# Interleaving the two expert-table passes of the PEER stage, with recycled on-chip slots for the activations

A Trainium2 kernel in Tile, reviewed for correctness before it was run.

## The reference

~~~python
import math
import jax, jax.numpy as jnp
from jax import lax
import numpy as np
D_MODEL = 1024
BATCH = 1
SEQ = 512
DEPTH = 1
RMS_EPS = 1e-6
NEG_INF = -1e30
S5_WIDTH = D_MODEL // 2
S5_GROUP = 16
S5_GROUPS = S5_WIDTH // S5_GROUP
S5_STATE = 64
N_Q_HEADS = 16
N_KV_HEADS = 4
HEAD_DIM = 64
Q_PER_KV = N_Q_HEADS // N_KV_HEADS
WINDOW = 128
ATTN_BLOCK = 128
N_BUCKETS = 32
MAX_DISTANCE = 128
PEER_HEADS = 8
PEER_KEY_DIM = 128
N_SUB_KEYS = 128
N_EXPERTS = N_SUB_KEYS * N_SUB_KEYS
PEER_TOPK = 16
PEER_TOKEN_BLOCK = 128
Q_WIDTH = N_Q_HEADS * HEAD_DIM
KV_WIDTH = N_KV_HEADS * HEAD_DIM
GATE_WIDTH = 2 * D_MODEL
IN_WIDTH = S5_WIDTH + Q_WIDTH + 2 * KV_WIDTH + GATE_WIDTH
kernel_name = "hybrid_s5_swa_peer_block"
def rms_norm(x, g):
    xf = x.astype(jnp.float32)
    r = lax.rsqrt(jnp.mean(xf * xf, axis=-1, keepdims=True) + RMS_EPS)
    return (xf * r).astype(x.dtype) * g
def _complex_scan_combine(c1, c2):
    a1r, a1i, b1r, b1i = c1
    a2r, a2i, b2r, b2i = c2
    ar = a2r * a1r - a2i * a1i
    ai = a2r * a1i + a2i * a1r
    br = a2r * b1r - a2i * b1i + b2r
    bi = a2r * b1i + a2i * b1r + b2i
    return (ar, ai, br, bi)
def s5_mixer(u, lam_re, lam_im, log_step, b_re, b_im, c_re, c_im, d_skip, w_glu):
    bsz, seq, _ = u.shape
    f32 = jnp.float32
    uf = u.astype(f32).reshape(bsz, seq, S5_GROUPS, S5_GROUP)
    lr, li = lam_re.astype(f32), lam_im.astype(f32)
    step = jnp.exp(log_step.astype(f32))[:, None]
    mag = jnp.exp(lr * step)
    abar_re = mag * jnp.cos(li * step)
    abar_im = mag * jnp.sin(li * step)
    den = lr * lr + li * li
    nr, ni = abar_re - 1.0, abar_im
    coef_re = ((nr * lr + ni * li) / den)[..., None]
    coef_im = ((ni * lr - nr * li) / den)[..., None]
    br, bi = b_re.astype(f32), b_im.astype(f32)
    bbar_re = coef_re * br - coef_im * bi
    bbar_im = coef_re * bi + coef_im * br
    bu_re = jnp.einsum('blgc,gpc->blgp', uf, bbar_re)
    bu_im = jnp.einsum('blgc,gpc->blgp', uf, bbar_im)
    a_re = jnp.broadcast_to(abar_re, bu_re.shape)
    a_im = jnp.broadcast_to(abar_im, bu_im.shape)
    _, _, h_re, h_im = lax.associative_scan(
        _complex_scan_combine, (a_re, a_im, bu_re, bu_im), axis=1)
    y = (jnp.einsum('blgp,gcp->blgc', h_re, c_re.astype(f32))
         - jnp.einsum('blgp,gcp->blgc', h_im, c_im.astype(f32))
         + d_skip.astype(f32) * uf)
    y = jax.nn.gelu(y.reshape(bsz, seq, S5_WIDTH), approximate=False).astype(u.dtype)
    ab = y @ w_glu
    a, b = jnp.split(ab, 2, axis=-1)
    return a * jax.nn.sigmoid(b)
def t5_bucket(dist):
    max_exact = N_BUCKETS // 2
    d_f = jnp.maximum(dist, 1).astype(jnp.float32)
    large = max_exact + (jnp.log(d_f / max_exact) / math.log(MAX_DISTANCE / max_exact)
                         * (N_BUCKETS - max_exact)).astype(jnp.int32)
    large = jnp.minimum(large, N_BUCKETS - 1)
    return jnp.where(dist < max_exact, dist, large)
def sliding_window_attention(q, k, v, q_norm_g, k_norm_g, rel_bias_table, sinks):
    bsz, seq, _ = q.shape
    nb = seq // ATTN_BLOCK
    q = rms_norm(q.reshape(bsz, seq, N_KV_HEADS, Q_PER_KV, HEAD_DIM), q_norm_g)
    k = rms_norm(k.reshape(bsz, seq, N_KV_HEADS, HEAD_DIM), k_norm_g)
    v = v.reshape(bsz, seq, N_KV_HEADS, HEAD_DIM)
    qb = q.reshape(bsz, nb, ATTN_BLOCK, N_KV_HEADS, Q_PER_KV, HEAD_DIM)
    def band(t):
        pad = jnp.pad(t, ((0, 0), (ATTN_BLOCK, 0), (0, 0), (0, 0)))
        prev = pad[:, :seq].reshape(bsz, nb, ATTN_BLOCK, N_KV_HEADS, HEAD_DIM)
        cur = t.reshape(bsz, nb, ATTN_BLOCK, N_KV_HEADS, HEAD_DIM)
        return jnp.concatenate([prev, cur], axis=2)
    kb, vb = band(k), band(v)
    scale = HEAD_DIM ** -0.5
    scores = jnp.einsum('bnqkgd,bnskd->bnkgqs', qb, kb).astype(jnp.float32) * scale
    qi = jnp.arange(ATTN_BLOCK)[:, None]
    si = jnp.arange(2 * ATTN_BLOCK)[None, :]
    dist = ATTN_BLOCK + qi - si
    band_ok = (dist >= 0) & (dist < WINDOW)
    bias = rel_bias_table.astype(jnp.float32)[t5_bucket(jnp.maximum(dist, 0))]
    bias = bias.transpose(2, 0, 1).reshape(N_KV_HEADS, Q_PER_KV, ATTN_BLOCK, 2 * ATTN_BLOCK)
    blk = jnp.arange(nb)[:, None, None]
    key_ok = (blk - 1) * ATTN_BLOCK + si[None] >= 0
    valid = (band_ok[None] & key_ok)[None, :, None, None]
    scores = jnp.where(valid, scores + bias, NEG_INF)
    sink = sinks.astype(jnp.float32).reshape(1, 1, N_KV_HEADS, Q_PER_KV, 1, 1)
    m = jnp.maximum(jnp.max(scores, axis=-1, keepdims=True), sink)
    p = jnp.exp(scores - m)
    p = p / (jnp.sum(p, axis=-1, keepdims=True) + jnp.exp(sink - m))
    out = jnp.einsum('bnkgqs,bnskd->bnqkgd', p.astype(vb.dtype), vb)
    return out.reshape(bsz, seq, Q_WIDTH)
def peer_mixer(xn, w_query, sub_keys, u_tab, v_tab):
    bsz, seq, d = xn.shape
    t = bsz * seq
    xt = xn.reshape(t, d)
    q = (xt @ w_query).reshape(t, PEER_HEADS, 2, PEER_KEY_DIM // 2)
    s = jnp.einsum('thkd,hknd->thkn', q, sub_keys).astype(jnp.float32)
    vals, idx = lax.top_k(s, PEER_TOPK)
    cand = (vals[:, :, 0, :, None] + vals[:, :, 1, None, :]).reshape(t, PEER_HEADS, PEER_TOPK * PEER_TOPK)
    best, pos = lax.top_k(cand, PEER_TOPK)
    i1 = jnp.take_along_axis(idx[:, :, 0], pos // PEER_TOPK, axis=-1)
    i2 = jnp.take_along_axis(idx[:, :, 1], pos % PEER_TOPK, axis=-1)
    expert = (i1 * N_SUB_KEYS + i2).reshape(t, PEER_HEADS * PEER_TOPK)
    gate = jax.nn.softmax(best, axis=-1).reshape(t, PEER_HEADS * PEER_TOPK)
    def block_fn(args):
        xb, eb, gb = args
        a = jnp.einsum('cd,ced->ce', xb, u_tab[eb]).astype(jnp.float32)
        w = (gb * jax.nn.gelu(a, approximate=False)).astype(xb.dtype)
        return jnp.einsum('ce,ced->cd', w, v_tab[eb])
    nblk = t // PEER_TOKEN_BLOCK
    out = lax.map(block_fn, (xt.reshape(nblk, PEER_TOKEN_BLOCK, d),
                             expert.reshape(nblk, PEER_TOKEN_BLOCK, -1),
                             gate.reshape(nblk, PEER_TOKEN_BLOCK, -1)))
    return out.reshape(bsz, seq, d)
def setup_inputs(seed: int = 0) -> dict:
    key = jax.random.key(seed)
    ks = jax.random.split(key, 26)
    f32 = jnp.float32
    L, D, G, P, C = DEPTH, D_MODEL, S5_GROUPS, S5_STATE, S5_GROUP
    nrm = lambda k, shape, s: jax.random.normal(k, shape, f32) * s
    inp = {}
    inp['x'] = nrm(ks[0], (BATCH, SEQ, D), 1.0)
    inp['ln1_g'] = 1.0 + nrm(ks[1], (L, D), 0.02)
    inp['w_in'] = nrm(ks[2], (L, D, IN_WIDTH), D ** -0.5)
    inp['b_gate'] = nrm(ks[3], (L, GATE_WIDTH), 0.02)
    inp['s5_lambda_re'] = -0.5 + nrm(ks[4], (L, G, P), 0.01)
    inp['s5_lambda_im'] = jnp.pi * jnp.arange(P, dtype=f32) + nrm(ks[5], (L, G, P), 0.01)
    inp['s5_log_step'] = jax.random.uniform(ks[6], (L, G), f32, math.log(1e-3), math.log(1e-1))
    inp['s5_b_re'] = nrm(ks[7], (L, G, P, C), (2 * C) ** -0.5)
    inp['s5_b_im'] = nrm(ks[8], (L, G, P, C), (2 * C) ** -0.5)
    inp['s5_c_re'] = nrm(ks[9], (L, G, C, P), P ** -0.5)
    inp['s5_c_im'] = nrm(ks[10], (L, G, C, P), P ** -0.5)
    inp['s5_d'] = nrm(ks[11], (L, G, C), 1.0)
    inp['s5_w_glu'] = nrm(ks[12], (L, S5_WIDTH, 2 * S5_WIDTH), S5_WIDTH ** -0.5)
    inp['w_s5_branch'] = nrm(ks[13], (L, S5_WIDTH, D), S5_WIDTH ** -0.5)
    inp['q_norm_g'] = 1.0 + nrm(ks[14], (L, HEAD_DIM), 0.02)
    inp['k_norm_g'] = 1.0 + nrm(ks[15], (L, HEAD_DIM), 0.02)
    inp['rel_bias_table'] = nrm(ks[16], (N_BUCKETS, N_Q_HEADS), 0.1)
    inp['attn_sinks'] = nrm(ks[17], (L, N_Q_HEADS), 0.5)
    inp['w_attn_branch'] = nrm(ks[18], (L, Q_WIDTH, D), Q_WIDTH ** -0.5)
    inp['w_out'] = nrm(ks[19], (L, D, D), D ** -0.5)
    inp['ln2_g'] = 1.0 + nrm(ks[20], (L, D), 0.02)
    inp['peer_w_query'] = nrm(ks[21], (L, D, PEER_HEADS * PEER_KEY_DIM), D ** -0.5)
    inp['peer_sub_keys'] = nrm(ks[22], (L, PEER_HEADS, 2, N_SUB_KEYS, PEER_KEY_DIM // 2), (PEER_KEY_DIM // 2) ** -0.5)
    inp['peer_u'] = nrm(ks[23], (L, N_EXPERTS, D), D ** -0.5)
    inp['peer_v'] = nrm(ks[24], (L, N_EXPERTS, D), D ** -0.5)
    return inp
def reference(x, ln1_g, w_in, b_gate, s5_lambda_re, s5_lambda_im, s5_log_step,
              s5_b_re, s5_b_im, s5_c_re, s5_c_im, s5_d, s5_w_glu, w_s5_branch,
              q_norm_g, k_norm_g, rel_bias_table, attn_sinks, w_attn_branch, w_out,
              ln2_g, peer_w_query, peer_sub_keys, peer_u, peer_v):
    splits = [S5_WIDTH, S5_WIDTH + Q_WIDTH, S5_WIDTH + Q_WIDTH + KV_WIDTH,
              S5_WIDTH + Q_WIDTH + 2 * KV_WIDTH]
    h = x
    for layer in range(DEPTH):
        xn = rms_norm(h, ln1_g[layer])
        proj = xn @ w_in[layer]
        u_s5, q, k, v, gate_logits = jnp.split(proj, splits, axis=-1)
        gates = jax.nn.sigmoid(gate_logits + b_gate[layer])
        g_s5, g_attn = jnp.split(gates, 2, axis=-1)
        y_s5 = s5_mixer(u_s5, s5_lambda_re[layer], s5_lambda_im[layer], s5_log_step[layer],
                        s5_b_re[layer], s5_b_im[layer], s5_c_re[layer], s5_c_im[layer],
                        s5_d[layer], s5_w_glu[layer]) @ w_s5_branch[layer]
        y_attn = sliding_window_attention(q, k, v, q_norm_g[layer], k_norm_g[layer],
                                          rel_bias_table, attn_sinks[layer]) @ w_attn_branch[layer]
        h = h + (g_s5 * y_s5 + g_attn * y_attn) @ w_out[layer]
        xn2 = rms_norm(h, ln2_g[layer])
        h = h + peer_mixer(xn2, peer_w_query[layer], peer_sub_keys[layer],
                           peer_u[layer], peer_v[layer])
    return h
_drawn_inputs = setup_inputs
def setup_inputs(seed=0):
    import zlib
    import numpy as np
    out = dict(_drawn_inputs(seed))
    spreads = {}
    factors = {'ln1_g': 8.0,
     'b_gate': 8.0,
     's5_lambda_re': 8.0,
     's5_lambda_im': 3.413,
     's5_log_step': 3.449,
     's5_b_re': 4.704,
     's5_b_im': 4.792,
     's5_c_re': 4.737,
     's5_c_im': 4.688,
     'q_norm_g': 8.0,
     'k_norm_g': 8.0,
     'rel_bias_table': 6.806,
     'attn_sinks': 8.0,
     'ln2_g': 8.0,
     'peer_w_query': 3.824,
     'peer_sub_keys': 3.831,
     'peer_u': 4.241,
     'peer_v': 3.823}
    for name, (base, spread) in spreads.items():
        noise = np.random.default_rng([zlib.crc32(name.encode()), seed]).standard_normal(out[name].shape)
        drawn = base * np.exp(spread * noise) if base else spread * noise
        out[name] = __import__('jax').numpy.asarray(drawn.astype(out[name].dtype))
    for name, factor in factors.items():
        out[name] = (out[name] * factor).astype(out[name].dtype)
    return out
~~~

## The kernel before

This version passed the check below.

Parts that the change does not touch are left out, as marked.

~~~python
import math
from contextlib import ExitStack
import numpy as np
import concourse.bass as bass
import concourse.tile as tile
from concourse import mybir
from concourse.masks import make_identity
F32 = mybir.dt.float32
F32R = mybir.dt.float32r
F16 = mybir.dt.float16
I32 = mybir.dt.int32
U32 = mybir.dt.uint32
AF = mybir.ActivationFunctionType
ALU = mybir.AluOpType
AX = mybir.AxisListType
T = 512
D = 1024
NT = T // 128
KD = D // 128
EPS = 1e-6
NEG = -1e30
def r32(ap):
    return ap.bitcast(F32)
def run_some(gen, credit, add):
    credit += add
    while credit > 0:
        c = next(gen, None)
        if c is None:
            return 0.0
        credit -= c
    return credit
def weave(main, total, other, cost):
    credit = 0.0
    for c in main:
        yield c
        credit += c * cost / total
        while credit > 0:
            c2 = next(other, None)
            if c2 is None:
                credit = -1e9
                break
# ... lines 42 to 44 left out
class Builder:
    RATE_A, RATE_S, RATE_V, RATE_G = 2.0, 1.2, 1.28, 6.0
    G0, S5C, G1, RATE_Q = 0, 70.0, 8.0, 3.0
    DEEP = 3
    AHEAD = 3
    NT0, NT1, KEY = 2, 2, 3
    ROWS = 2
    LAG = 1
    RATE_H, RATE_T, END = 5.5, 6.0, 2
    POOL_U, POOL_R = 2, (0,)
    RES, WB, SOLO = (15, 7), (3, 3), 2.0
# ... lines 56 to 60 left out
    def nm(self, s):
        self.n += 1
        return f"{s}_{self.n}"
    def split(self, hi, lo, src, half=False):
        if half:
            self.nc.scalar.activation(hi, src, AF.Copy, scale=0.5)
            self.nc.vector.scalar_tensor_tensor(lo, src, 0.5, r32(hi), op0=ALU.mult, op1=ALU.subtract)
        else:
            self.nc.scalar.copy(hi, src)
            self.nc.vector.tensor_sub(lo, src, r32(hi))
# ... lines 71 to 75 left out
    def rsqrt(self, pool, ms, n, newton=1):
        nc = self.nc
        s = pool.tile([128, n], F32, tag="rs_s", name=self.nm("rs_s"))
        y = pool.tile([128, n], F32, tag="rs_y", name=self.nm("rs_y"))
        t = pool.tile([128, n], F32, tag="rs_t", name=self.nm("rs_t"))
        nc.scalar.sqrt(s, ms)
        nc.vector.reciprocal(y, s)
        for _ in range(newton):
# ... lines 84 to 86 left out
            nc.vector.tensor_mul(y, y, t)
        return y
    def unit(self, *loads):
        nc = self.nc
        raw = self.wb.tile([128, D], F32, tag="raw", name=self.nm("raw"), bufs=self.WB[0])
        for view, src in loads:
            nc.sync.dma_start(out=view(raw), in_=src)
        self.units += 1
        return self.unit_split(raw, self.units >= 0 and self.units % self.POOL_U in self.POOL_R)
    def unit_split(self, raw, pool_lo=False):
        hi = self.wb.tile([128, D], F32R, tag="hi", name=self.nm("hi"), bufs=self.WB[1])
        lo = self.wb.tile([128, D], F32R, tag="lo", name=self.nm("lo"), bufs=self.WB[1])
        self.nc.scalar.copy(hi, raw)
        (self.nc.gpsimd if pool_lo else self.nc.vector).tensor_sub(lo, raw, r32(hi))
        return hi, lo
    def unit_cols(self, w, c0, cols):
        n = D // cols
        src = w[:, c0:c0 + cols].rearrange("(k p) c -> p k c", p=128)
        view = lambda t: t.rearrange("p (k c) -> p k c", c=cols)
        assert src.shape[1] == n
        return [view(t) for t in self.unit((view, src))]
    def norm(self, pool, xts):
        nc = self.nc
        n = len(xts)
        ss = pool.tile([128, n], F32, tag="n_ss", name=self.nm("n_ss"))
        for i, xt in enumerate(xts):
            sq = pool.tile([128, D], F32, tag=f"n_sq{i % 2}", name=self.nm("n_sq"), bufs=1)
            if i % 2:
                nc.vector.scalar_tensor_tensor(sq, xt, 1.0, xt, op0=ALU.mult, op1=ALU.mult, accum_out=ss[:, i:i + 1])
            else:
                nc.scalar.activation(sq, xt, AF.Square, accum_out=ss[:, i:i + 1])
        nc.vector.tensor_scalar(ss, ss, 1.0 / D, EPS, op0=ALU.mult, op1=ALU.add)
        r = self.rsqrt(pool, ss, n)
        for i, xt in enumerate(xts):
            if i % 2:
                nc.scalar.activation(xt, xt, AF.Copy, scale=r[:, i:i + 1])
            else:
                nc.vector.tensor_scalar(xt, xt, r[:, i:i + 1], None, op0=ALU.mult)
    def norm_T(self, xts, gT, hi, lo, j0):
        nc = self.nc
        n = len(xts)
        cols = slice(j0 * 128, (j0 + n) * 128)
        for k in range(KD):
            ps = self.ptr.tile([128, n * 128], F32, tag="tr", name=self.nm("ntr"))
# ... lines 131 to 135 left out
    def rms_rows(self, pool, xts, r):
        nc = self.nc
        n = len(xts)
        ss = pool.tile([128, n], F32, name="x_ss")
        for j, xt in enumerate(xts):
            sq = pool.tile([128, D], F32, tag="x_sq", name=self.nm("x_sq"), bufs=2)
            if j % 2:
                nc.vector.scalar_tensor_tensor(sq, xt, 1.0, xt, op0=ALU.mult, op1=ALU.mult, accum_out=ss[:, j:j + 1])
            else:
                nc.scalar.activation(sq, xt, AF.Square, accum_out=ss[:, j:j + 1])
        nc.vector.tensor_scalar(ss, ss, 1.0 / D, EPS, op0=ALU.mult, op1=ALU.add)
        nc.vector.tensor_copy(r, self.rsqrt(pool, ss, n))
    def x_part(self, i, g1, xh, xl):
        nc = self.nc
        raw = self.wb.tile([128, 2, T], F32, tag="raw", name=self.nm("xraw"), bufs=self.WB[0])
        src = self.i["xT"][:, 2 * i:2 * i + 2, :]
        if i == 0:
            for c in range(2):
                nc.sync.dma_start(out=raw[:, c], in_=src[:, c])
        else:
            nc.sync.dma_start(out=raw, in_=src)
        def split(c):
            k = 2 * i + c
            g = g1[:, k:k + 1]
            nc.scalar.activation(xh[:, k, :], raw[:, c, :], AF.Copy, scale=g)
            nc.vector.scalar_tensor_tensor(xl[:, k, :], raw[:, c, :], g, r32(xh[:, k, :]), op0=ALU.mult, op1=ALU.subtract)
        return split
    def poly(self, p, r, coefs):
        nc = self.nc
# ... lines 165 to 167 left out
    def round_(self, out, x, scale):
# ... lines 169 to 172 left out
        nc.vector.tensor_scalar(out, out, -magic, None, op0=ALU.add)
    def reduce_(self, r, x, k, parts, tmp):
        nc = self.nc
        src = x
        for c in parts:
            nc.vector.scalar_tensor_tensor(r, k, -c, src, op0=ALU.mult, op1=ALU.add)
            src = r
    def exp_(self, pool, x, tag):
        nc = self.nc
        mk = lambda s, dt=F32: pool.tile([128, 16], dt, tag=f"x_{s}", name=self.nm(f"x_{s}"))
        out = pool.tile([128, 16], F32, tag=tag, name=self.nm(tag))
# ... lines 184 to 192 left out
        nc.vector.tensor_mul(out, p, ki.bitcast(F32))
        return out
    def sincos_(self, pool, x):
        nc = self.nc
        mk = lambda s: pool.tile([128, 16], F32, tag=f"sc_{s}", name=self.nm(f"sc_{s}"))
# ... lines 198 to 225 left out
        nc.vector.tensor_sub(cs, cs, t)
        return sn, cs
    def cmul(self, pool, outr, outi, ar, ai, br, bi, shape, tag, eng=None):
        eng = eng or self.nc.vector
        sl = tuple(slice(None) for _ in shape)
        t1 = pool.tile(shape, F32, tag=f"cm1{tag}", name=self.nm("cm1"))
        t2 = pool.tile(shape, F32, tag=f"cm2{tag}", name=self.nm("cm2"))
        t3 = pool.tile(shape, F32, tag=f"cm3{tag}", name=self.nm("cm3"))
        t4 = pool.tile(shape, F32, tag=f"cm4{tag}", name=self.nm("cm4"))
# ... lines 235 to 237 left out
        eng.tensor_mul(t4, ai, br)
        for o in (outr if isinstance(outr, list) else [(outr, sl)]):
            eng.tensor_sub(o[0], t1[o[1]], t2[o[1]])
        for o in (outi if isinstance(outi, list) else [(outi, sl)]):
            eng.tensor_add(o[0], t3[o[1]], t4[o[1]])
    def s5_params(self, P, tp, res):
        nc, I = self.nc, self.i
        t16 = lambda s: P.tile([128, 16], F32, name=self.nm(s))
# ... lines 246 to 249 left out
        b_re, b_im, c_re, c_im = (P.tile([128, 16, 16], F32, name=self.nm("bc")) for _ in range(4))
# ... lines 251 to 255 left out
        a1 = tp.tile([128, 16], F32, name="ang1")
# ... lines 257 to 314 left out
        co, si = (P.tile([128, 16, 128], F32, name=n) for n in ("co", "si"))
# ... lines 316 to 318 left out
        for zr, zi in turns:
            b = lambda a: a[:, :, None].to_broadcast([128, 16, m])
            step = 16 if m < 16 else 256 // m
            for g in range(0, 16, step):
                G = slice(g, g + step)
# ... lines 324 to 326 left out
        f_re = P.tile([128, 16, 5, 2, 16], F32, name="f_re")
        f_im = P.tile([128, 16, 5, 2, 16], F32, name="f_im")
        el = [P.tile([128, 16, 128], F32, name=f"el{i}") for i in range(2)]
        tt = P.tile([128, 16, 128], F32, name="tt")
        i4 = tp.tile([128, 32], F32, name="i4")
# ... lines 332 to 337 left out
        w_re = tp.tile([128, 8, 4, 2, 16], F32, name="w_re")
        w_im = tp.tile([128, 8, 4, 2, 16], F32, name="w_im")
        bb_re, bb_im = tp.tile(sh, F32, name="bb_re"), tp.tile(sh, F32, name="bb_im")
        for t in (w_re, w_im):
            nc.gpsimd.memset(t, 0.0)
        for gh in range(2):
            G = slice(8 * gh, 8 * gh + 8)
# ... lines 345 to 356 left out
            for g0 in range(0, 8, 4):
                GG = slice(8 * gh + g0, 8 * gh + g0 + 4)
                for src, dst in ((w_re, el[0]), (w_im, el[1])):
                    ps = self.ptr.tile([128, 4, 128], F32, tag="tr", name=self.nm("wtr"))
# ... lines 361 to 363 left out
                ps = self.ptr.tile([128, 4, 128], F32, tag="tr", name=self.nm("kps"))
                wr = [tp.tile([128, 4, 4, 32], F32, tag=f"wrep{i}", name=self.nm("wrep")) for i in range(2)]
# ... lines 366 to 372 left out
                di = tp.tile([128, 4, 32], F32, tag="di", name=self.nm("di"))
# ... lines 374 to 381 left out
    def s5_mix(self, pool, S, up, yg):
        nc = self.nc
        for k in range(4):
            g0 = 4 * k
            G = slice(g0, g0 + 4)
            mk = lambda n: pool.tile([128, 4, 128], F32, tag=f"m_{n}", name=self.nm(f"m_{n}"))
            pe = []
            for i in range(2):
                ps = self.pmm.tile([128, 4, 128], F32, tag="mm", name=self.nm("eps"))
# ... lines 391 to 416 left out
            py = self.pmm.tile([128, 4, 128], F32, tag="mm", name=self.nm("yps"))
# ... lines 418 to 426 left out
    def proj_u(self, xh, xl, up):
        nc = self.nc
        for kk in range(4):
            wh, wl = self.unit_cols(self.i["w_in"], kk * 128, 128)
            ps = self.psc.tile([128, T], F32, tag="sc", name=self.nm("ups"))
            for k in range(KD):
                self.mm3(ps, wh[:, k, :], wl[:, k, :], xh[:, k, :], xl[:, k, :], k == 0, k == KD - 1)
            ut = self.ep.tile([128, T], F32, tag="e2", name=self.nm("ut"), bufs=1)
# ... lines 435 to 441 left out
    def proj_tok(self, xh, xl, c0, evac, x_part=None):
        ps = [self.pmm.tile([128, 512], F32, tag="mm", name=self.nm("tps")) for _ in range(NT)]
# ... lines 444 to 458 left out
    def proj_kv(self, xh, xl, kv, pool, before):
        nc = self.nc
        ss = pool.tile([128, NT * 4], F32, name="k_ss")
        def ev(j, ps):
            r = self.rx[:, j:j + 1]
            nc.scalar.activation(kv[:, :, j, :], ps.rearrange("p (w c) -> p w c", w=2), AF.Copy, scale=r)
            sq = self.ep.tile([128, 512], F32, tag="e2", name=self.nm("sq"), bufs=1)
# ... lines 466 to 473 left out
    def proj_q(self, xh, xl, ssq, qd, pool):
        nc = self.nc
        ep = self.ep
        for g in range(2):
            def ev_q(j, ps, g=g):
                qt = ep.tile([128, 512], F32, tag="e1", name=self.nm("qt"))
                sq = ep.tile([128, 512], F32, tag="e2", name=self.nm("sq"), bufs=1)
# ... lines 481 to 487 left out
        rms = pool.tile([128, NT * 16], F32, name="rms")
        nc.vector.tensor_scalar(rms, ssq.rearrange("p a b -> p (a b)"), 1.0 / 64, EPS, op0=ALU.mult, op1=ALU.add)
        self.rq = self.rsqrt(pool, rms, NT * 16).rearrange("p (a b) -> p a b", b=16)
    def proj_gates(self, xh, xl, bg, gd):
        nc = self.nc
        for m in range(16):
            wh, wl = self.unit_cols(self.i["w_in"], 2048 + m * 128, 128)
            ps = self.gpsum[0].tile([128, T], F32, tag=self.gpsum[1], name=self.nm("gps"))
            for k in range(KD):
                self.mm3(ps, wh[:, k, :], wl[:, k, :], xh[:, k, :], xl[:, k, :], k == 0, k == KD - 1)
            g = self.ep.tile([128, T], F32, tag="e1", name=self.nm("gt"))
# ... lines 499 to 502 left out
    def kv_prep(self, kv, kH, kL, vH, vL, gk):
        nc = self.nc
        for pr in range(2):
            ps = self.ptr.tile([128, T], F32, tag="tr", name=self.nm("ktr"))
# ... lines 507 to 517 left out
    def attn_q(self, pool, n, qd, gq):
        nc = self.nc
        q = pool.tile([128, D], F32, tag="a_q", name=self.nm("a_q"), bufs=1)
        nc.sync.dma_start(out=q, in_=qd[n])
        qs = pool.tile([128, 16, 128], F32R, tag="a_qs", name=self.nm("a_qs"))
        for g in range(2):
            ps = self.ptr.tile([128, 4, 128], F32, tag="tr", name=self.nm("qtr"))
# ... lines 525 to 535 left out
    def attn_scores(self, pool, n, kvh, qs, rq, bias, sink, kH, kL):
        nc = self.nc
        T_ = lambda sh, tag: pool.tile(sh, F32, tag=tag, name=self.nm(tag), bufs=4)
        w = 128 if n == 0 else 256
        k0 = 0 if n == 0 else (n - 1) * 128
        H = slice(4 * kvh, 4 * kvh + 4)
        sc = T_([128, 4, 256], "a_sc")[:, :, :w]
        for i in range(4):
            h = 4 * kvh + i
            if i % 2 == 0:
                ps = self.psc.tile([128, 2, 256], F32, tag="sc", name=self.nm("scp"))
# ... lines 547 to 562 left out
    def attn_pv(self, pool, n, kvh, sc, vH, vL, aH, aL, psum):
# ... lines 564 to 566 left out
        po = psum[0].tile([128, 4, 128], F32, tag=psum[1], name=self.nm("pvo"))
        half, v = divmod(kvh, 2)
        for kk in range(nk):
            ps = self.ptr.tile([128, 4, 128], F32, tag="tr", name=self.nm("ptr"))
            for i in range(4):
                nc.tensor.transpose(ps[:, i, :], sc[:, i, kk * 128:kk * 128 + 128], self.ident)
            ph = pool.tile([128, 4, 128], F32R, tag="a_ph", name=self.nm("a_ph"))
            pl = pool.tile([128, 4, 128], F32R, tag="a_pl", name=self.nm("a_pl"))
# ... lines 575 to 581 left out
    def bias_table(self, pool, dp):
        nc, I = self.nc, self.i
        tab = pool.tile([32, 16], F32, name="rb_t")
        oh = pool.tile([32, 384], F32, name="rb_o")
        mk = pool.tile([16, 384], F32, name="rb_m")
# ... lines 587 to 589 left out
        ps = self.ptr.tile([16, 384], F32, tag="tr", name="rb_p")
        nc.tensor.matmul(ps, tab, oh, start=True, stop=True)
        nc.vector.tensor_add(mk, mk, ps)
        bd = dp.tile([16, 128, 384], F32, name="bias_d")
        nc.scalar.dma_start(out=bd, in_=mk[:, None, :].to_broadcast([16, 128, 384]))
        return bass.AP(tensor=bd.tensor, offset=bd.offset + 127, ap=[[383, 128], [128 * 384, 16], [1, 256]])
    def glu(self, pool, yg, zH, zL):
        nc = self.nc
        yh = pool.tile([128, 4, T], F32R, name="yg_h")
        yl = pool.tile([128, 4, T], F32R, name="yg_l")
# ... lines 600 to 602 left out
        for c in range(4):
# ... lines 604 to 608 left out
            for part in (1, 0):
                p = self.pmm.tile([128, T], F32, tag="mm", name=self.nm("glp"))
# ... lines 611 to 613 left out
            sg = self.ep.tile([128, T], F32, tag="e1", name=self.nm("sg"))
            nc.scalar.activation(sg, ps[0], AF.Tanh, scale=0.5)
            z = self.ep.tile([128, T], F32, tag="e2", name=self.nm("z"), bufs=1)
# ... lines 617 to 621 left out
    def s5_branch(self, zH, zL, gd, sd):
        nc = self.nc
        for blk in range(4):
            wh, wl = self.unit_cols(self.i["w_s5b"], blk * 256, 256)
            for cc in range(2):
                m = 2 * blk + cc
                c = slice(cc * 128, cc * 128 + 128)
                ps = self.pmm.tile([128, T], F32, tag="mm", name=self.nm("sbp"))
                for k in range(4):
                    self.mm3(ps, wh[:, k, c], wl[:, k, c], zH[:, k, :], zL[:, k, :], k == 0, k == 3)
                g = self.ep.tile([128, T], F32, tag="e3", name=self.nm("gl"), bufs=1)
                nc.scalar.dma_start(out=g, in_=gd[m])
                o = self.ep.tile([128, T], F32, tag="e1", name=self.nm("sbo"))
# ... lines 635 to 637 left out
    def attn_branch(self, pool, half, aH, aL, gd, sd, mH, mL, psum):
# ... lines 639 to 642 left out
        for m in range(8):
# ... lines 644 to 646 left out
            mk = lambda n: pool.tile([128, 256], F32, tag=n, name=self.nm(n))
# ... lines 648 to 650 left out
            ps = psum[0].tile([128, T], F32, tag=psum[1], name=self.nm("abp"))[:, 0:256]
# ... lines 652 to 657 left out
    def x_rows(self, pool, j0):
        h = [pool.tile([128, D], F32, tag=f"h{j}", name=self.nm("h")) for j in range(2)]
# ... lines 660 to 662 left out
    def out_proj(self, mH, mL, h):
        nc = self.nc
        po = [[self.pmm.tile([128, 512], F32, tag="mm", name=self.nm("ops")) for _ in range(2)] for _ in range(2)]
# ... lines 666 to 673 left out
    def pool(self, es, name, **kw):
        return es.enter_context(self.tc.tile_pool(name=name, bufs=kw.pop("bufs", 1), **kw))
    def front(self, hd, ah, ys):
        tc, nc, I, L = self.tc, self.nc, self.i, self.pool
        R = "right"
        dp = self.dp
        qd = dp.tile([NT, 128, D], F32, name="q_d")
        gd = dp.tile([16, 128, T], F32, name="g_d")
        sd = dp.tile([8, 128, T], F32, name="s_d")
# ... lines 683 to 686 left out
        ssq = kp.tile([128, NT, 16], F32, name="ssq")
        small = {}
        for n, c in (("g1", KD), ("b_gate", 16), ("gq", 1), ("gk", 1)):
            small[n] = kp.tile([128, c], F32, name=n + "_s")
            (nc.sync if n == "g1" else nc.scalar).dma_start(out=small[n], in_=I[n])
        sink = kp.tile([128, 16], F32, name="sink")
# ... lines 693 to 696 left out
        yg = L(ys, "yp", side=R).tile([128, 4, 4, 128], F32, name="yg")
        xs = ys.enter_context(ExitStack())
        xp = L(xs, "xp", side=R)
        xh = xp.tile([128, KD, T], F32R, name="xh")
        xl = xp.tile([128, KD, T], F32R, name="xl")
        self.rb = xp.tile([128, T], F32, name="rb")
        vs = xs.enter_context(ExitStack())
        kv = L(vs, "kvp", side=R).tile([128, 2, NT, 256], F32, name="kv")
        with ExitStack() as ss:
            sp = L(ss, "s5p")
            up = sp.tile([128, 16, 128], F32, name="up")
            self.rx = kp.tile([128, NT], F32, name="rx")
            rb = self.rb
            def rows():
                with tc.tile_pool(name="np", bufs=1, side=R) as np_:
                    xts = [np_.tile([128, D], F32, name=f"n_x{j}") for j in range(NT)]
# ... lines 713 to 715 left out
                    ps = self.ptr.tile([128, T], F32, tag="tr", name="rb_ps")
                    for j in range(NT):
                        rr = np_.tile([128, 128], F32, tag="rr", name=self.nm("rr"), bufs=2)
# ... lines 719 to 732 left out
            with tc.tile_pool(name="tp", bufs=1, side=R) as tp:
                bias_src = self.bias_table(tp, dp)
                S = {}
                for _ in weave(proj(), 82.0 + 5.2 * self.G0, self.s5_params(sp, tp, S), self.S5C):
                    pass
            with tc.tile_pool(name="smp", bufs=1, side=R) as smp:
# ... lines 739 to 742 left out
        bias = a2.tile([128, 16, 256], F32, name="bias")
        nc.scalar.dma_start(out=bias, in_=bias_src)
        kH = a2.tile([128, 4, T], F32R, name="kH")
        kL = a2.tile([128, 4, T], F32R, name="kL")
        vH = a2.tile([128, NT, 256], F32R, name="vH")
        vL = a2.tile([128, NT, 256], F32R, name="vL")
# ... lines 749 to 753 left out
        def scores(n, kvh):
            if n not in qs:
                qs[n] = self.attn_q(a3, n, qd, gq)
            wait.append((n, kvh, self.attn_scores(a3, n, kvh, qs[n], self.rq, bias, sink, kH, kL)))
        units = [(n, kvh) for n in range(NT) for kvh in range(4)]
        for u in units[:self.DEEP]:
# ... lines 760 to 764 left out
        aH = ap.tile([128, 8, T], F32R, name="aH")
        aL = ap.tile([128, 8, T], F32R, name="aL")
        zs = ExitStack()
        zp = L(zs, "zp", side=R)
        zH = zp.tile([128, 4, T], F32R, name="zH")
        zL = zp.tile([128, 4, T], F32R, name="zL")
# ... lines 771 to 774 left out
        def fill2():
            zs.close()
            mp = L(ms0, "mp0", side=R)
            m0.extend(mp.tile([128, 8, 256], F32R, name=n) for n in ("m0H", "m0L"))
            h0.extend(self.x_rows(mp, 0))
            with tc.tile_pool(name="bp0", bufs=2, side=R) as bp:
# ... lines 781 to 795 left out
        for u in units[self.DEEP:]:
            scores(*u)
            more(pvs)
            self.attn_pv(a3, *wait.pop(0), vH, vL, aH, aL, (self.pmm, "mm"))
            pvs += 1
            more(pvs)
# ... lines 802 to 805 left out
        self.units = -1000
        while wait:
            self.attn_pv(a3, *wait.pop(0), vH, vL, aH, aL, (self.psc, "sc"))
            state[1] = run_some(second, state[1], self.RATE_T)
        for _ in second:
# ... lines 811 to 814 left out
    def sub_keys(self, pool, tmp):
        nc = self.nc
        kh = pool.tile([128, 8, 256], F32R, name="keys_h")
        kl = pool.tile([128, 8, 256], F32R, name="keys_l")
        for g in range(2):
            G = slice(4 * g, 4 * g + 4)
            raw = tmp.tile([128, D], F32, tag="n_sq0", name=self.nm("keys"), bufs=1)
# ... lines 822 to 828 left out
    def query(self, pool, half, xh, xl, keys, S):
# ... lines 830 to 832 left out
        def scores(h, qh, ql):
            ps = self.pmm.tile([128, 2, 256], F32, tag="mm", name=self.nm("sps"))
# ... lines 835 to 840 left out
        for h in range(8):
            wh, wl = self.unit_cols(self.i["w_query"], h * 128, 128)
            ps = self.psc.tile([128, T], F32, tag="sc", name=self.nm("qps"))[:, 0:256]
# ... lines 844 to 847 left out
            qh = pool.tile([128, 256], F32R, tag="qh", name=self.nm("qh"), bufs=2)
            ql = pool.tile([128, 256], F32R, tag="ql", name=self.nm("ql"), bufs=2)
# ... lines 850 to 853 left out
    def top16(self, pool, lists, n):
        nc = self.nc
        s2 = [pool.tile([128, n], F32, tag=f"t_s2_{n}", name=self.nm("t_s2"), bufs=4) for _ in lists]
# ... lines 857 to 866 left out
    def rank_tables(self, pool):
        nc = self.nc
        self.rank = pool.tile([128, 16, 128], F16, name="rank")
        nc.gpsimd.iota(self.rank, pattern=[[1, 16], [0, 128]], base=0, channel_multiplier=0, allow_small_or_imprecise_dtypes=True)
        self.begin = pool.tile([128, 8, 128], F16, name="begin")
        self.length = pool.tile([128, 8, 128], F16, name="length")
# ... lines 873 to 878 left out
    def topk(self, pool, S, i12, gate):
        nc = self.nc
        mk = lambda sh, n, dt=F32, **kw: pool.tile(sh, dt, tag=f"t_{n}", name=self.nm(f"t_{n}"), **kw)
# ... lines 882 to 947 left out
    def gate_matrix(self, pool, i12, gate, Gd, tile_no, cost=1.25):
        nc = self.nc
        mk = lambda sh, n, dt=F32, **kw: pool.tile(sh, dt, tag=f"g_{n}", name=self.nm(f"g_{n}"), **kw)
        fl = lambda a: a.rearrange("p a b -> p (a b)")
        ps = self.ptr.tile([128, 4, 128], F32, tag="tr", name=self.nm("gtr"))
# ... lines 953 to 956 left out
        nc.scalar.copy(iT, ps[:, 0:2, :])
        gs = mk([128, 128], "gs")
        gf = mk([128, 128], "gf")
        gh = mk([128, 128], "gh", F16)
        gl = mk([128, 128], "gl", F16)
        nc.vector.tensor_scalar(gs, ps[:, 2, :], 4096.0, None, op0=ALU.mult)
        nc.vector.tensor_copy(gh, gs)
        nc.vector.tensor_copy(gf, gh)
        nc.vector.tensor_sub(gl, gs, gf)
        yield 1.0
        TS, TB = self.TS, 8
        for t0 in range(0, 128, TS):
            st = mk([128, 128, TS], "st", bufs=2)
            for t1 in range(t0, t0 + TS, TB):
# ... lines 971 to 980 left out
                for ta in range(0, TB, 4):
                    pg = self.pmm.tile([128, 4, 128], F32, tag="mm", name=self.nm("pg"))
# ... lines 983 to 989 left out
    def table_load(self, u):
        raw = self.wb.tile([128, D], F32, tag="raw", name=self.nm("t_raw"), bufs=self.WB[0])
        if u < 128:
            self.nc.sync.dma_start(out=raw.rearrange("p (k e) -> p k e", e=128), in_=self.i["peer_uT"][u])
        else:
            self.nc.sync.dma_start(out=raw, in_=self.i["peer_v"][(u - 128) * 128:(u - 127) * 128, :])
        return raw
    def a_mm(self, hl, xh, xl, dst):
        nc = self.nc
        nt = xh.shape[-1]
        hi, lo = (t.rearrange("p (k e) -> p k e", e=128) for t in hl)
        ps = self.psc.tile([128, T], F32, tag="sc", name=self.nm("pa"))[:, 0:nt]
        for k in range(KD):
            self.mm3(ps, hi[:, k, :], lo[:, k, :], xh[:, k, :], xl[:, k, :], k == 0, k == KD - 1)
        nc.scalar.activation(dst, ps, AF.Gelu)
    def g_load(self, pool, b, Gd):
        g = pool.tile([128, Gd.shape[0], self.GB, self.TS], F32, tag="v_g", name=self.nm("v_g"), bufs=2)
        self.nc.sync.dma_start(out=g, in_=Gd[:, :, b:b + self.GB, :].rearrange("g p b t -> p g b t"))
        return g
    def w_prep(self, pool, a, g):
        nc = self.nc
        w = pool.tile(list(a.shape), F32, tag="v_w", name=self.nm("v_w"), bufs=2)
        wh = pool.tile(list(a.shape), F32R, tag="v_wh", name=self.nm("v_wh"), bufs=3)
        wl = pool.tile(list(a.shape), F32R, tag="v_wl", name=self.nm("v_wl"), bufs=3)
        sp = lambda t: t.rearrange("p (g t) -> p g t", t=self.TS)
        nc.vector.tensor_mul(sp(w), sp(a), g)
        self.split(wh, wl, w)
        return wh, wl
    def v_mm(self, hl, w, po, first, last):
        mm = self.nc.tensor.matmul
        (hi, lo), (wh, wl) = hl, w
        for j in range(len(po)):
            c = slice(j * 128, j * 128 + 128)
            hs = [slice(0, 512), slice(512, 1024)]
            for i in range(2):
                mm(po[j][i], wh[:, c], hi[:, hs[i]], start=first, stop=False)
                mm(po[j][i], wh[:, c], lo[:, hs[i]], start=False, stop=False)
            for i in range(2):
                mm(po[j][i], wl[:, c], hi[:, hs[i]], start=False, stop=last)
    def sparse_tile(self, pool, rows_pool, xrow, ef, gate, hd, out):
        nc = self.nc
        fl = lambda a: a.rearrange("p a b -> p (a b)")
        ei = pool.tile([128, 128], I32, name="sp_ei")
        nc.vector.tensor_copy(ei, fl(ef))
        av = pool.tile([128, 128], F32, name="sp_a")
        acc = pool.tile([128, D], F32, name="sp_acc")
        nc.scalar.dma_start(out=acc, in_=hd)
        GS, AHEAD = 32, self.AHEAD
        us, vs = ([(n, s) for s in range(128)] for n in ("peer_u", "peer_v"))
        rows, us = us[:GS], us[GS:]
        while vs:
            group, vs = vs[:GS], vs[GS:]
            rows, us = rows + us[:self.LAG], us[self.LAG:]
            rows.append(("gelu", group[0][1]))
            for v in group:
                rows.append(v)
                if us and us[0][1] < group[-1][1] + 1 + GS:
                    rows.append(us.pop(0))
        kinds, rows = rows, [r for r in rows if r[0] != "gelu"]
        got = {}
        def gather(k):
            if k < len(rows):
                n, s = rows[k]
                got[k] = rows_pool.tile([128, D], F32, tag="sp_row", name=self.nm("sp_row"), bufs=AHEAD + 1)
# ... lines 1054 to 1059 left out
        for n, s in kinds:
# ... lines 1061 to 1065 left out
            gather(k + AHEAD)
            r = got.pop(k)
            k += 1
            if n == "peer_u":
                nc.vector.scalar_tensor_tensor(r, r, 1.0, xrow, op0=ALU.mult, op1=ALU.mult, accum_out=av[:, s:s + 1])
            else:
                nc.vector.scalar_tensor_tensor(acc, r, av[:, s:s + 1], acc, op0=ALU.mult, op1=ALU.add)
            yield 1.2
        nc.sync.dma_start(out=out, in_=acc)
    def run(self, out):
        tc, nc, I, L = self.tc, self.nc, self.i, self.pool
        PS = bass.MemoryType.PSUM
        ET = mybir.EngineType
        NB, DT = 128, T - 128
        with ExitStack() as fs:
            dp = L(fs, "dp2", space=bass.MemoryType.DRAM)
            hd = dp.tile([NT, 128, D], F32, name="h_d")
            self.TS, self.GB = 16, 8
            Gd = dp.tile([DT // self.TS, 128, NB, self.TS], F32, name="G_d")
            Ad = dp.tile([NB, 128, DT], F32, name="A_d")
            self.dp = dp
            self.wb = L(fs, "wb")
            self.psc = L(fs, "psc", bufs=2, space=PS)
            gs = fs.enter_context(ExitStack())
            self.ptr = L(gs, "ptr", bufs=2, space=PS)
            self.pmm = L(gs, "pmm", bufs=4, space=PS)
            with ExitStack() as ys:
                aH, aL, gd, sd, m0, h0, ms0 = self.front(hd, ys, ys)
                sq = L(fs, "spq")
                xrow = sq.tile([128, D], F32, name="xrow")
                ef0 = sq.tile([128, 8, 16], F32, name="ef0")
                gate0 = sq.tile([128, 8, 16], F32, name="gate0")
                xp = L(fs, "xp2")
                xh, xl = (xp.tile([128, KD, T], F32R, name=n) for n in ("x2h", "x2l"))
                ms = fs.enter_context(ExitStack())
                mp = L(ms, "mp")
                m1 = [mp.tile([128, 8, 256], F32R, name=n) for n in ("m1H", "m1L")]
                np_ = L(ms, "np2", bufs=1)
                g2 = np_.tile([128, KD], F32, name="g2")
# ... lines 1105 to 1114 left out
                with tc.tile_pool(name="bp", bufs=2, side="right") as bp:
                    for m, _ in enumerate(self.attn_branch(bp, 1, aH, aL, gd, sd, *m1, (self.psc, "sc"))):
                        if m == self.NT0:
                            self.norm_T(h0, g2, xh, xl, 0)
                        if m == self.KEY:
                            keys = self.sub_keys(qp, np_)
            Sa = L(fs, "Sa", side="right")
            Sb = L(fs, "Sb", side="right")
            rs = fs.enter_context(ExitStack())
            tp = L(rs, "tkp", side="right")
            self.rank_tables(tp)
            mkS = lambda pool, j: pool.tile([128, 8, 2, 128], F32, tag="S", name=f"S{j}", bufs=2)
            S = [mkS((Sa, Sa, Sb, Sb)[j], j) for j in range(NT)]
            for _ in self.out_proj(*m1, h1):
                pass
            rest_half(h1, 1)
            for m, _ in enumerate(self.query(qp, 0, xh, xl, keys, S)):
                if m == self.NT1:
                    self.norm_T(h1, g2, xh, xl, 2)
            N1, N2 = self.RES
            free = []
            gp = []
            self.ready = self.done = False
            fl = lambda a: a.rearrange("p a b -> p (a b)")
            def early():
                before = None
                for j in range(NT):
                    i12 = tp.tile([128, 2, 128], F32, tag="i12", name=self.nm("i12"), bufs=2)
                    if j == 0:
                        gate = gate0
                    else:
                        gate = tp.tile([128, 8, 16], F32, tag="gate", name=self.nm("gate"), bufs=2)
                    work = self.topk(tp, S[j], i12, gate)
                    yield from weave(work, 31.0, before, 23.0) if before else work
                    if j == 0:
                        nc.vector.scalar_tensor_tensor(fl(ef0), i12[:, 0], 128.0, i12[:, 1], op0=ALU.mult, op1=ALU.add)
                    self.ready = True
                    more = (Sa, Sa, Sb, Sb)[j].tile([128, 2048], F32, tag="S", name=f"A_mid{j}", bufs=2)
                    free.extend(more[:, n * DT:n * DT + DT] for n in range(2048 // DT))
                    if j:
                        before = self.gate_matrix(gp[0], i12, gate, Gd, j - 1, 1.25 if j < NT - 1 else self.SOLO)
                yield from before
                self.done = True
            bg, t_bg, t_sp = early(), 0.0, 0.0
            for _ in self.query(qp, 1, xh, xl, keys, S[2:]):
                t_bg = run_some(bg, t_bg, self.RATE_Q)
            ms.close()
            rows = L(fs, "rows")
            A1 = L(fs, "ares1").tile([128, N1, DT], F32, name="A_first")
            free[:0] = [A1[:, n, :] for n in range(N1)]
            sparse = self.sparse_tile(sq, rows, xrow, ef0, gate0, hd[0], out[0])
            self.units = -1000
            gp.append(L(rs, "gmp", side="right"))
            raws, parts, ws, gg, as_ = {}, {}, {}, {}, {}
            A2 = po = vp = None
            with tc.manual_schedule(engines={ET.DVE, ET.Pool}):
                for u in range(-4, 2 * NB):
                    if u + 4 < 2 * NB:
                        raws[u + 4] = self.table_load(u + 4)
                    if u + 2 >= 0 and u + 2 < 2 * NB:
                        parts[u + 2] = self.unit_split(raws.pop(u + 2))
                    if vp:
                        b = u + 8 - NB
                        if 0 <= b < NB and b % self.GB == 0:
                            gg[b] = self.g_load(vp, b, Gd)
                        b = u + 4 - NB
                        if 0 <= b < NB and b not in as_:
                            as_[b] = vp.tile([128, DT], F32, tag="v_a", name=self.nm("v_a"), bufs=4)
                            nc.sync.dma_start(out=as_[b], in_=Ad[b])
                        b = u + 2 - NB
                        if 0 <= b < NB:
                            ws[b] = self.w_prep(vp, as_.pop(b), gg[b - b % self.GB][:, :, b % self.GB, :])
                    if u < 0:
                        continue
                    if u < NB:
                        kept = bool(free)
                        dst = free.pop(0) if kept else self.wb.tile([128, DT], F32, tag="u_g", name=self.nm("u_g"), bufs=2)
                        self.a_mm(parts.pop(u), xh[:, :, 128:], xl[:, :, 128:], dst)
                        if kept:
                            as_[u] = dst
                        else:
                            nc.scalar.dma_start(out=Ad[u], in_=dst)
                        t_bg = run_some(bg, t_bg, self.RATE_A)
                        if u >= 4 and self.ready:
                            t_sp = run_some(sparse, t_sp, self.RATE_S)
                        if u == NB - 10:
                            for _ in bg:
                                pass
                        if A2 is None and self.done:
                            rs.close()
                            gs.close()
                            pv = L(fs, "pv", space=PS)
                            po = [[pv.tile([128, 512], F32, name=f"po{j}{i}") for i in range(2)] for j in range(DT // 128)]
                            A2 = L(fs, "ares2", side="right").tile([128, N2, DT], F32, name="A_last")
                            free.extend(A2[:, n, :] for n in range(N2))
                            vp = L(fs, "vp", side="right")
                    else:
                        b = u - NB
                        if b == NB - self.END:
                            for _ in sparse:
                                pass
                        if b == NB - 1:
                            fo = [self.wb.tile([128, D], F32, tag="raw", name=self.nm("fo"), bufs=self.WB[0])
                                  for j in range(DT // 128)]
                            for j, o in enumerate(fo):
                                nc.scalar.dma_start(out=o, in_=hd[j + 1])
                        self.v_mm(parts.pop(u), ws.pop(b), po, b == 0, b == NB - 1)
                        t_sp = run_some(sparse, t_sp, self.RATE_V)
                for j in range(DT // 128):
                    for i in range(2):
                        c = slice(512 * i, 512 * i + 512)
                        nc.vector.tensor_add(fo[j][:, c], fo[j][:, c], po[j][i])
                        (nc.scalar if i else nc.sync).dma_start(out=out[j + 1][:, c], in_=fo[j][:, c])
    def consts(self, pool):
        nc = self.nc
        self.ident = pool.tile([128, 128], F32, name="ident")
        make_identity(nc, self.ident)
        first = pool.tile([128, 1], F32, name="first")
        nc.vector.memset(first, 0.0)
        nc.scalar.activation(first, first, AF.Square)
        self.iota16 = pool.tile([128, 128, 8], F16, name="iota16")
        nc.gpsimd.iota(self.iota16, pattern=[[1, 128], [0, 8]], base=0, channel_multiplier=0, allow_small_or_imprecise_dtypes=True)
def block_kernel(tc, ins, out):
    b = Builder(tc, ins, None)
    with tc.tile_pool(name="cp", bufs=1) as cp:
        b.consts(cp)
        b.run(out)
def lay(inp):
# ... lines 1243 to 1260 left out
    o["s5_d"] = f(np.tile(i["s5_d"][0].reshape(16, 32).T, (4, 1)))
# ... lines 1262 to 1265 left out
    o["gq"] = f(np.tile(i["q_norm_g"][0], 2)[:, None])
    o["gk"] = f(np.tile(i["k_norm_g"][0], 2)[:, None])
# ... lines 1268 to 1280 left out
    o["peer_uT"] = f(i["peer_u"][0].reshape(128, 128, KD, 128).transpose(0, 3, 2, 1))
    return o
def kernel(**inputs):
    import concourse.bacc as _bacc
# ... lines 1285 to 1289 left out
    for name, a in arrays.items():
        ins[name] = nc.dram_tensor(name, a.shape, mybir.dt.from_np(a.dtype), kind="ExternalInput").ap()
    out = nc.dram_tensor("out_0_dram", (NT, 128, D), F32, kind="ExternalOutput").ap()
    with _tile.TileContext(nc, schedule_with_timeline_sim=True) as tc:
        block_kernel(tc, ins, out)
    r = _run(nc, [arrays], core_ids=[0])
    return r.results[0]["out_0_dram"].reshape(1, T, D)
~~~

## The change

The dense PEER part used to run all 128 U-table blocks and then all 128 V-table blocks. The new version runs 80 U blocks alone while top-k and the gate matrices finish. It then mixes the other 48 U blocks among the V blocks through an explicit `order` list with look-ahead. Each resident activation slot returns to `free` once `w_prep` has consumed it, so later U blocks can stay in SBUF without the extra `A_last` buffer. Background and sparse work is re-paced with new rates.

~~~diff
--- before.py
+++ after.py
@@ -42,18 +42,19 @@
             credit -= c2
             yield c2
     yield from other
 class Builder:
-    RATE_A, RATE_S, RATE_V, RATE_G = 2.0, 1.2, 1.28, 6.0
+    RATE_A, RATE_S, RATE_V, RATE_G = 2.6, 0.84, 1.4, 6.0
+    ALONE = 80
     G0, S5C, G1, RATE_Q = 0, 70.0, 8.0, 3.0
     DEEP = 3
     AHEAD = 3
     NT0, NT1, KEY = 2, 2, 3
     ROWS = 2
     LAG = 1
     RATE_H, RATE_T, END = 5.5, 6.0, 2
     POOL_U, POOL_R = 2, (0,)
-    RES, WB, SOLO = (15, 7), (3, 3), 2.0
+    RES, WB, SOLO = 15, (3, 3), 2.0
     def __init__(self, tc, ins, outs, dbg=None):
         self.tc, self.nc, self.i, self.o = tc, tc.nc, ins, outs
         self.dbg = dbg or {}
         self.n = 0
@@ -1130,9 +1131,9 @@
             rest_half(h1, 1)
             for m, _ in enumerate(self.query(qp, 0, xh, xl, keys, S)):
                 if m == self.NT1:
                     self.norm_T(h1, g2, xh, xl, 2)
-            N1, N2 = self.RES
+            N1 = self.RES
             free = []
             gp = []
             self.ready = self.done = False
             fl = lambda a: a.rearrange("p a b -> p (a b)")
@@ -1165,62 +1166,72 @@
             sparse = self.sparse_tile(sq, rows, xrow, ef0, gate0, hd[0], out[0])
             self.units = -1000
             gp.append(L(rs, "gmp", side="right"))
             raws, parts, ws, gg, as_ = {}, {}, {}, {}, {}
-            A2 = po = vp = None
+            po = vp = None
+            order, n = [(0, u) for u in range(self.ALONE)], self.ALONE
+            for b in range(NB):
+                while n < NB and (n - self.ALONE) * (NB - 28) <= b * (NB - self.ALONE):
+                    order.append((0, n))
+                    n += 1
+                order.append((1, b))
+            homes = {}
+            def ahead(i, n):
+                return order[i + n] if 0 <= i + n < len(order) else (2, 0)
             with tc.manual_schedule(engines={ET.DVE, ET.Pool}):
-                for u in range(-4, 2 * NB):
-                    if u + 4 < 2 * NB:
-                        raws[u + 4] = self.table_load(u + 4)
-                    if u + 2 >= 0 and u + 2 < 2 * NB:
-                        parts[u + 2] = self.unit_split(raws.pop(u + 2))
+                for i in range(-4, len(order)):
+                    v, b = ahead(i, 4)
+                    if v < 2:
+                        raws[v, b] = self.table_load(v * NB + b)
+                    if ahead(i, 2)[0] < 2:
+                        parts[ahead(i, 2)] = self.unit_split(raws.pop(ahead(i, 2)))
                     if vp:
-                        b = u + 8 - NB
-                        if 0 <= b < NB and b % self.GB == 0:
+                        v, b = ahead(i, 8)
+                        if v == 1 and b % self.GB == 0:
                             gg[b] = self.g_load(vp, b, Gd)
-                        b = u + 4 - NB
-                        if 0 <= b < NB and b not in as_:
+                        v, b = ahead(i, 4)
+                        if v == 1 and b not in as_:
                             as_[b] = vp.tile([128, DT], F32, tag="v_a", name=self.nm("v_a"), bufs=4)
                             nc.sync.dma_start(out=as_[b], in_=Ad[b])
-                        b = u + 2 - NB
-                        if 0 <= b < NB:
+                        v, b = ahead(i, 2)
+                        if v == 1:
                             ws[b] = self.w_prep(vp, as_.pop(b), gg[b - b % self.GB][:, :, b % self.GB, :])
-                    if u < 0:
+                            if b in homes:
+                                free.append(homes.pop(b))
+                    if i < 0:
                         continue
-                    if u < NB:
+                    v, b = order[i]
+                    if v == 0:
                         kept = bool(free)
                         dst = free.pop(0) if kept else self.wb.tile([128, DT], F32, tag="u_g", name=self.nm("u_g"), bufs=2)
-                        self.a_mm(parts.pop(u), xh[:, :, 128:], xl[:, :, 128:], dst)
+                        self.a_mm(parts.pop((0, b)), xh[:, :, 128:], xl[:, :, 128:], dst)
                         if kept:
-                            as_[u] = dst
+                            as_[b] = homes[b] = dst
                         else:
-                            nc.scalar.dma_start(out=Ad[u], in_=dst)
-                        t_bg = run_some(bg, t_bg, self.RATE_A)
-                        if u >= 4 and self.ready:
-                            t_sp = run_some(sparse, t_sp, self.RATE_S)
-                        if u == NB - 10:
-                            for _ in bg:
-                                pass
-                        if A2 is None and self.done:
-                            rs.close()
-                            gs.close()
-                            pv = L(fs, "pv", space=PS)
-                            po = [[pv.tile([128, 512], F32, name=f"po{j}{i}") for i in range(2)] for j in range(DT // 128)]
-                            A2 = L(fs, "ares2", side="right").tile([128, N2, DT], F32, name="A_last")
-                            free.extend(A2[:, n, :] for n in range(N2))
-                            vp = L(fs, "vp", side="right")
+                            nc.scalar.dma_start(out=Ad[b], in_=dst)
                     else:
-                        b = u - NB
                         if b == NB - self.END:
                             for _ in sparse:
                                 pass
                         if b == NB - 1:
                             fo = [self.wb.tile([128, D], F32, tag="raw", name=self.nm("fo"), bufs=self.WB[0])
                                   for j in range(DT // 128)]
                             for j, o in enumerate(fo):
                                 nc.scalar.dma_start(out=o, in_=hd[j + 1])
-                        self.v_mm(parts.pop(u), ws.pop(b), po, b == 0, b == NB - 1)
-                        t_sp = run_some(sparse, t_sp, self.RATE_V)
+                        self.v_mm(parts.pop((1, b)), ws.pop(b), po, b == 0, b == NB - 1)
+                    if not vp:
+                        t_bg = run_some(bg, t_bg, self.RATE_A)
+                        if i == self.ALONE - 10:
+                            for _ in bg:
+                                pass
+                    if i >= 4 and self.ready:
+                        t_sp = run_some(sparse, t_sp, self.RATE_V if vp else self.RATE_S)
+                    if not vp and self.done:
+                        rs.close()
+                        gs.close()
+                        pv = L(fs, "pv", space=PS)
+                        po = [[pv.tile([128, 512], F32, name=f"po{j}{i}") for i in range(2)] for j in range(DT // 128)]
+                        vp = L(fs, "vp", side="right")
                 for j in range(DT // 128):
                     for i in range(2):
                         c = slice(512 * i, 512 * i + 512)
                         nc.vector.tensor_add(fo[j][:, c], fo[j][:, c], po[j][i])
~~~

## The check

The check is the build for the chip, then a run in the instruction-level simulator with its race detector on. The run must end, and the outputs must be finite and agree with the reference within bounds. The ways it can end:

A. it passes
B. a data race: two accesses to the same memory (SBUF, PSUM or DRAM) that nothing orders, a PSUM bank conflict among them
C. a semaphore race: a wait that different increments can meet, or an increment or clear that is not ordered with a wait and can change what the wait sees
D. deadlock or hang: instructions wait on each other for ever, whether the build finds the cycle, the simulator stops, or the run times out
E. NaN or inf turns up in an output or on the way
F. wrong values: finite, but they differ from the reference by more than the check allows
G. a read of memory that was never written or still holds another tile's data, or an access out of bounds
H. the build refuses the kernel: no space, an operand or instruction that the hardware rules do not allow, or a check of the builder such as low-precision accumulation
I. the chip stops the program with an error

## The review, before the run

**The order list.** `order[0..79]` are U blocks, `order[80]` is `(0, 80)` and `order[81]` is `(1, 0)`. U block n is placed before the first V block b with `(n - 80) * 100 <= 48 * b`. Block 127 therefore needs 4700 <= 48b, which gives b = 98. All 128 U blocks are present, the length is 256, and the last entry is `(1, 127)`. Every U block precedes its V block by a wide margin; the tightest is block 127, with 29 entries between. Neither `as_[b]` nor the `Ad[b]` load can come before its producer.

**Set-up of `vp` and `po`.** The first use of `vp` is the gate load for `(1, 0)` at i = 73 (`ahead(i, 8)`). The `Ad` check follows at i = 77 and `w_prep` at i = 79. If background work is not finished earlier, `if i == self.ALONE - 10` drains it at i = 70. The same trip then runs `if not vp and self.done`, three trips early. Finishing sooner is harmless. All `Gd` writes precede any `g_load` in program order.

**Recycled homes (least trusted place).** `free.append(homes.pop(b))` comes after the `w_prep` call whose `tensor_mul` reads the slot. The next `AF.Gelu` into that slice is later in program order, so Tile sees a write after a read on the same tile and orders ACT behind DVE. `as_.pop(b)` removes the only other reference. Slices are disjoint: 15 in `A_first`, and five of 384 columns in each 2048-column `A_mid`. When `free` is empty, the block goes through `u_g` and `Ad[b]`, as before. A late U block that spills is still written to `Ad` long before its load.

**Slots, counted at trip i.**
- `raw` holds i+2, i+3 and i+4, which fits 3. At the last trip all are split, so the three `fo` tiles fit.
- `hi` and `lo` hold i, i+1 and i+2, which fits 3.
- `v_wh` and `v_wl` hold at most three V blocks, and `v_a` at most three of 4.
- `v_g` has 2 slots. The load for block 16 is emitted at pos(16)-8, at least one trip after pos(7), while `w_prep` for block 7 was emitted at pos(7)-2. The old group is already consumed.

**Deadlock under `manual_schedule`.** DVE and Pool keep program order. A recycled Gelu may wait for a `w_prep` two entries ahead, but that call is emitted earlier in the same trip. That `w_prep` needs only slots held by V blocks at earlier trips. No DVE instruction waits on a later one.

**PSUM.** `psc` holds 2 banks and `pv` takes the 6 given back by `ptr` and `pmm`. The six V accumulations now stay open while U groups start. The Trainium skill's PSUM page says a starting matmul clears the written bits only of its own bank and quadrants. U groups use `psc` banks, and each `po[j][i]` fills its own bank, so nothing is cleared across groups. `start` occurs only at b == 0 and `stop` at b == 127, the final V entry.

**Keys and names.** `table_load(v * NB + b)` selects the U or V row block correctly. `parts` and `raws` use tuple keys consistently. The comprehension variables `i` and `n` do not leak into the loop, and `RES` is now an integer read as `N1 = self.RES`.

**Sparse tile.** Only its pacing changes. `ready` still guards `ef0`. The drain at b == 126 completes the generator, and later `run_some` calls return 0.0.

**Space and numerics.** Removing seven `A_last` slots frees 10.5 KiB per partition, and no tag gains buffers. The V sums run in the same block order with the same splits, so values should match the earlier version.

The remaining doubt is the scheduler meeting a slot order on an engine outside the manual set that this count missed.

Chances: A 0.91, B 0.015, C 0.005, D 0.03, E 0.005, F 0.01, G 0.01, H 0.01, I 0.005.

Forecast: A

## The result

The version passed the check. It also gave the right result on a Trainium2 chip.

## An earlier try

An earlier version of this change produced NaN or inf:

~~~text
NonfiniteError: A_d_72 has 49152 nan elements, 100%
~~~

From that version to this one:

~~~diff
--- before.py
+++ after.py
@@ -1164,19 +1164,19 @@
             A1 = L(fs, "ares1").tile([128, N1, DT], F32, name="A_first")
             free[:0] = [A1[:, n, :] for n in range(N1)]
             sparse = self.sparse_tile(sq, rows, xrow, ef0, gate0, hd[0], out[0])
             self.units = -1000
             gp.append(L(rs, "gmp", side="right"))
             raws, parts, ws, gg, as_ = {}, {}, {}, {}, {}
             po = vp = None
             order, n = [(0, u) for u in range(self.ALONE)], self.ALONE
             for b in range(NB):
-                while n < NB and (n - self.ALONE) * NB <= b * (NB - self.ALONE):
+                while n < NB and (n - self.ALONE) * (NB - 28) <= b * (NB - self.ALONE):
                     order.append((0, n))
                     n += 1
                 order.append((1, b))
             homes = {}
             def ahead(i, n):
                 return order[i + n] if 0 <= i + n < len(order) else (2, 0)
             with tc.manual_schedule(engines={ET.DVE, ET.Pool}):
                 for i in range(-4, len(order)):
                     v, b = ahead(i, 4)
~~~

## Why

**Lead of each U block over its V block.** At trip i the loop tests the V entry four places ahead with `if v == 1 and b not in as_`. If the block is not there, it loads `Ad[b]`. The call to `a_mm`, and the later `as_[b] = homes[b] = dst` or store to `Ad[b]`, come further down the trip. U block b must therefore stand at least five entries before V block b.

In the earlier try the test was `(n - self.ALONE) * NB <= b * (NB - self.ALONE)`. Block 127 needs 47 * 128 = 6016 <= 48b, so it stands before V block 126. The list ends (0, 127), (1, 126), (1, 127), a lead of two. The load of `Ad[127]` is emitted two entries before the block is computed. `w_prep` for it comes in the trip that computes it, but above `a_mm`.

Block 126 has a lead of exactly five and block 125 a lead of seven, so only block 127 fails. The report names 49152 NaN elements, and one block of `Ad` is 128 * 384 = 49152. The simulator fills unwritten memory with NaN, so this fits.

With `NB - 28` block 127 needs 4700 <= 48b, so b = 98. The lead is 30, the smallest of the blocks placed in the mix. By the same count a constant of 3 would give a lead of five and 2 a lead of four (not run).

**Recycled slices.** `w_prep` reads the slice, and only then does `free.append(homes.pop(b))` offer it. A Gelu that takes it follows in program order on the same tile, so Tile makes the write wait for the read. Appending before `w_prep` would still be safe within that trip, since `a_mm` comes lower. Appending at the look-ahead of four would let a Gelu overwrite values not yet used (not run).

**Hand-over to `vp`.** V block 0 stands at entry 81, so its gate load is due at i = 73. The drain at `i == self.ALONE - 10` is at 70, and `vp` exists from the end of that trip at the latest. A drain at 73 could leave `vp` unset when that trip tests it. `gg[0]` would then be missing at i = 79 (not run).

**PSUM.** The `po` sums stay open while U groups start. Each `po[j][i]` is 512 fp32 wide and fills a bank, and U groups use the two `psc` banks. The Trainium skill's "PSUM — Partial Sum Buffer" says a starting matmul clears written bits only in its own bank and quadrants. Putting a U group into a `po` bank would clear the partial sum's bits (not run).

**Slots.** `raw`, `hi`, `lo`, `v_wh` and `v_wl` each need at most three of three. `gg` loads are eight entries ahead, and the older group's last `w_prep` has been emitted by then.

**Not settled.** The message does not name the block; that it is 127 rests on the count. Whether that block was kept or spilled in the earlier try is not shown, though either way the load came first. The runs say nothing about speed.

## On a chip

The chip run gave the right result, which the simulator pass alone does not show, for Gelu among the rest. The Trainium skill's "ScalarE: Activation LUTs" says the chip evaluates such functions from piecewise-cubic tables with a per-function error budget. Whether a read of an unwritten `Ad` block would show as plainly on a chip as it does with NaN fill rests on nothing shown.

## The review in hindsight

The forecast was right. The deciding step was the count in the order list: "Block 127 therefore needs 4700 <= 48b, which gives b = 98", with "the tightest is block 127, with 29 entries between". The earlier try failed on exactly this quantity, with a lead of two for the same block.

One small flaw is that the review calls the margin "wide" without stating the lead required. That lead is five entries: the load tests `ahead(i, 4)` at the top of the trip and `a_mm` runs lower down. Writing that number beside the 30 would have shown how much the `- 28` buys.

The place it named as least trusted, the recycled slices, held. The earlier try shows that the placement of late U blocks was the more fragile part.

## What to carry to other kernels

When two passes that ran one after the other are interleaved, count for every block, the last above all, the distance between its producer and its consumer, and compare it with the longest look-ahead at which the consumer's side loads or reads what that producer writes. Include the order inside one trip: a load at the top of a trip does not see what the same trip writes lower down. Program order is what Tile's dependencies follow, so a load emitted before its store reads what was there before. A NaN count equal to one block suggests that a whole block was read before it was written; it does not say how many blocks are misplaced.
